# A change to a kernel

A Trainium2 kernel in raw Bass. Each change is traced through the code before it is run; then its result is given, and at the end why.

## The inputs

From the reference program:

~~~python
D_MODEL = 1024
BATCH = 1
SEQ = 256
DEPTH = 2
MLSTM_HEADS = 4
MLSTM_QK_DIM = 128
MLSTM_V_DIM = 256
MLSTM_CHUNK = 64
CONV_K = 4
SB_HEADS = 16
SB_HEAD_DIM = D_MODEL // SB_HEADS
Q_BLOCK = 128
N_EXPERTS = 64
TOP_K = 8
N_GROUPS = 8
TOPK_GROUPS = 4
EXPERT_FF = 128
SHARED_FF = 256
ROUTED_SCALE = 2.5
EPS = 1e-6
MLSTM_QK = MLSTM_HEADS * MLSTM_QK_DIM
MLSTM_V = MLSTM_HEADS * MLSTM_V_DIM
SB_WIDTH = SB_HEADS * SB_HEAD_DIM
IN_WIDTH = 2 * MLSTM_QK + 2 * MLSTM_V + 2 * MLSTM_HEADS + 3 * SB_WIDTH + 2 * D_MODEL
kernel_name = 'hybrid_mlstm_stickbreak_moe'
_drawn_inputs = setup_inputs
def setup_inputs(seed: int = 0) -> dict:
    key = jax.random.key(seed)
    ks = jax.random.split(key, 24)
    nrm = lambda k, shape, sc: jax.random.normal(k, shape, jnp.float32) * sc
    E, F, FS = N_EXPERTS, EXPERT_FF, SHARED_FF
    return {
        'x': nrm(ks[0], (BATCH, SEQ, D_MODEL), 1.0),
        'c': nrm(ks[1], (BATCH, D_MODEL), 1.0),
        'ada_w': nrm(ks[2], (DEPTH, D_MODEL, 6 * D_MODEL), 0.5 * D_MODEL ** -0.5),
        'ada_b': nrm(ks[3], (DEPTH, 6 * D_MODEL), 0.02),
        'norm1_w': 1.0 + nrm(ks[4], (DEPTH, D_MODEL), 0.05),
        'w_in': nrm(ks[5], (DEPTH, D_MODEL, IN_WIDTH), D_MODEL ** -0.5),
        'conv_w': nrm(ks[6], (DEPTH, CONV_K, 2 * MLSTM_QK), CONV_K ** -0.5),
        'conv_b': nrm(ks[7], (DEPTH, 2 * MLSTM_QK), 0.02),
        'm_igate_b': nrm(ks[8], (DEPTH, MLSTM_HEADS), 0.1),
        'm_fgate_b': 3.0 + nrm(ks[9], (DEPTH, MLSTM_HEADS), 0.5),
        'm_norm_w': 1.0 + nrm(ks[10], (DEPTH, MLSTM_V), 0.05),
        'w_proj_a': nrm(ks[11], (DEPTH, MLSTM_V, D_MODEL), MLSTM_V ** -0.5),
        'w_proj_b': nrm(ks[12], (DEPTH, SB_WIDTH, D_MODEL), SB_WIDTH ** -0.5),
        'w_out': nrm(ks[13], (DEPTH, D_MODEL, D_MODEL), D_MODEL ** -0.5),
        'norm2_w': 1.0 + nrm(ks[14], (DEPTH, D_MODEL), 0.05),
        'router_w': nrm(ks[15], (DEPTH, D_MODEL, E), D_MODEL ** -0.5),
        'router_b': nrm(ks[16], (DEPTH, E), 0.01),
        'w_gate': nrm(ks[17], (DEPTH, E, D_MODEL, F), D_MODEL ** -0.5),
        'w_up': nrm(ks[18], (DEPTH, E, D_MODEL, F), D_MODEL ** -0.5),
        'w_down': nrm(ks[19], (DEPTH, E, F, D_MODEL), F ** -0.5),
        'sh_gate': nrm(ks[20], (DEPTH, D_MODEL, FS), D_MODEL ** -0.5),
        'sh_up': nrm(ks[21], (DEPTH, D_MODEL, FS), D_MODEL ** -0.5),
        'sh_down': nrm(ks[22], (DEPTH, FS, D_MODEL), FS ** -0.5),
        'final_norm_w': 1.0 + nrm(ks[23], (D_MODEL,), 0.05),
    }
def setup_inputs(seed=0):
    import zlib
    import numpy as np
    out = dict(_drawn_inputs(seed))
    spreads = {}
    factors = {'conv_b': 4.56, 'm_igate_b': 64.0}
    for name, (base, spread) in spreads.items():
        noise = np.random.default_rng([zlib.crc32(name.encode()), seed]).standard_normal(out[name].shape)
        drawn = base * np.exp(spread * noise) if base else spread * noise
        out[name] = __import__('jax').numpy.asarray(drawn.astype(out[name].dtype))
    for name, factor in factors.items():
        out[name] = (out[name] * factor).astype(out[name].dtype)
    return out
~~~

## The kernel

This version passes the check below. Parts that the changes do not touch are left out, as marked.

~~~python
from contextlib import ExitStack
import concourse.bass as bass
from concourse import mybir
F32 = mybir.dt.float32
F32R = mybir.dt.float32r
ALU = mybir.AluOpType
ACT = mybir.ActivationFunctionType
AX = mybir.AxisListType
P = 128
EPS = 1e-6
ROUTED_SCALE = 2.5
TOP_K, TOPK_GROUPS, N_GROUPS = 8, 4, 8
RING = 4
AHEAD = RING - 1
MASKED = -1e30
FAR = 3e38
# ... lines 17 to 23 stand in the diff
def hold(eng, sem):
    eng.sem_inc(sem, 1)
class Steps:
    def __init__(self, eng, sem, per_layer):
        self.eng, self.sem, self.per_layer = eng, sem, per_layer
# ... lines 29 to 36 left out
    def link(self, ins):
        self.count(ins)
        self.wait_for(self.k)
def trunk(nc, x, c, ada_w, ada_b, norm1_w, w_in, conv_w, conv_b, m_igate_b, m_fgate_b, m_norm_w,
          w_proj_a, w_proj_b, w_out, norm2_w, router_w, router_b, w_gate, w_up, w_down,
          sh_gate, sh_up, sh_down, final_norm_w, gates_dram, out):
    _, T, D = x.shape
    L = ada_w.shape[0]
    TB, KB = T // P, D // P
    E, FF = w_gate.shape[1], w_gate.shape[3]
    H = m_igate_b.shape[1]
    QK = conv_w.shape[2] // (2 * H)
    V = w_proj_a.shape[1] // H
    DH = 64
    NPAIR = D // (2 * DH)
# ... lines 52 to 55 left out
    EG = E // N_GROUPS
    CAUSAL = T + P
    PAIRS_IT, SB_U = 4, 16
    SBQ = [1, 4, 8, 12]
    ML_U = 8
    PJ_U = 4
# ... lines 62 to 65 left out
    g_out = g_pj + KB // 2 * PJ_U // RING
    g_moe = g_out + 3
    g_post = g_moe + E * 3 // RING
    GL = g_post + 1
    NVAL = NPAIR // 2 + H
    with ExitStack() as ctx:
        def sb(name, shape, dt=F32):
            return ctx.enter_context(nc.sbuf_tensor(name, shape, dt))
        def sem(name):
            return ctx.enter_context(nc.semaphore(name))
        PS = ctx.enter_context(nc.psum_tensor("PS", [P, 8, 512], F32))
# ... lines 77 to 81 left out
        x_sb = sb("x_sb", [P, TB, D])
        h_hi = sb("h_hi", [P, KB, T], F32R)
        h_lo = sb("h_lo", [P, KB, T], F32R)
        hm_hi = sb("hm_hi", [P, KB, T], F32R)
        hm_lo = sb("hm_lo", [P, KB, T], F32R)
        hs_hi = sb("hs_hi", [P, KB, T], F32R)
# ... lines 88 to 98 stand in the diff
        sp_lo = sb("sp_lo", [P, 2, CAUSAL], F32R)
# ... lines 100 to 105 stand in the diff
        v_hi = sb("v_hi", [P, TB, VA], F32R)
        v_lo = sb("v_lo", [P, TB, VA], F32R)
        sv_hi = sb("sv_hi", [P, TB, 2 * P], F32R)
        sv_lo = sb("sv_lo", [P, TB, 2 * P], F32R)
        qk_pad = sb("qk_pad", [P, 2, NT - 1 + T])
        conv = sb("conv", [P, 2, T])
        sig = sb("sig", [P, 2, T])
        mo_sb = sb("mo_sb", [P, 2, T])
# ... lines 114 to 116 left out
        ident = sb("ident", [P, P])
        ident_r = sb("ident_r", [P, P], F32R)
        ones = sb("ones", [P, P])
        negmask = sb("negmask", [P, P], F32R)
        negtri = sb("negtri", [P, P], F32R)
        negones = sb("negones", [P, P], F32R)
# ... lines 123 to 126 left out
        NROW = NT * KB + 2 * KB
        par_rows = sb("par_rows", [NROW, P])
        par = sb("par", [P, NROW])
# ... lines 130 to 135 left out
        st = sb("st", [P, 8, 2])
        rb = sb("rb", [P, E])
        sc = sb("sc", [P, TB, E])
        sel = sb("sel", [P, TB, E])
        rep = sb("rep", [P, TB, E])
        gts = sb("gts", [P, TB, E])
        m8 = sb("m8", [P, TB, N_GROUPS, 8])
        gp = sb("gp", [P, TB, 16])
# ... lines 144 to 150 stand in the diff
        r_i, r_f, r_b, r_m, r_t, r_e = rows
        w_s0, w_s1 = M_sb, att[:].rearrange("p a b -> p (a b)")[:, 0:H * P].rearrange("p (h t) -> p h t", h=H)
        S_f, S_hi, S_lo = sp[:, 0, :], sp_hi[:, 0, :], sp_lo[:, 0, :]
# ... lines 154 to 170 left out
        adan_used = sem("adan_used")
# ... lines 172 to 178 stand in the diff
        h_ready = sem("h_ready")
# ... lines 180 to 189 left out
# ... lines 190 to 195 stand in the diff
        ln_ready = sem("ln_ready")
# ... lines 197 to 200 left out
        att_ready = sem("att_ready")
# ... lines 202 to 226 left out
        sg_ready = sem("sg_ready")
# ... lines 228 to 235 stand in the diff
        gT_stored = sem("gT_stored")
# ... lines 237 to 244 left out
        pool_held, pe_held, dve_held = sem("pool_held"), sem("pe_held"), sem("dve_held")
# ... lines 246 to 253 stand in the diff
            def load(src, g, i, width=1024):
                sp_e.wait_ge(lo_ready, g * RING + i + 1)
                sp_e.dma_start(raw[:, i % RING, 0:width].rearrange("p (k n) -> p k n", n=src.shape[-1]),
# ... lines 257 to 327 left out
        def _(pool):
# ... lines 329 to 385 left out
            with pool.Fori(0, L) as l:
# ... lines 387 to 401 left out
                load_small(g1_sb[:], ada_b[ds(l), 2 * D:3 * D].to_broadcast([P, D]))
                load_small(rb[:], router_b[ds(l), :].to_broadcast([P, E]))
# ... lines 404 to 409 stand in the diff
                hold(pool, pool_held)
# ... lines 411 to 414 left out
                pool.wait_ge(gT_ready, l * 1 + 1)
                hold(pool, pool_held)
                pool.dma_start(gates_dram, gT).then_inc(gT_stored, 16)
# ... lines 418 to 452 left out
        def _(act):
            act.wait_ge(c_loaded, 16)
            nc.scalar.activation(c_sb[:, 1, :], c_sb[:, 0, :], ACT.Sigmoid).then_inc(sig_ready, 1)
            def split(g, i, width=1024):
                act.wait_ge(unit_used, g * RING + i + 1)
                act.wait_ge(raw_loaded[i % RING], (g + i // RING + 1) * 16)
                nc.scalar.activation(w_hi[:, i % RING, 0:width], raw[:, i % RING, 0:width], ACT.Copy
# ... lines 460 to 483 stand in the diff
                act.wait_ge(row_v, l * 3 + 3)
                nc.scalar.activation(r_t, r_t, ACT.Exp, scale=-1.0).then_inc(row_a, 1)
# ... lines 486 to 488 left out
                nc.scalar.activation(r_e, r_e, ACT.Exp, scale=-1.0).then_inc(row_a, 1)
                with act.Fori(0, NPAIR // PAIRS_IT) as it:
                    gi = g + g_sb + it * (SB_U // RING)
# ... lines 492 to 499 stand in the diff
                        act.wait_ge(av_done, n + 1)
                        for a in range(2):
                            q = slice(a * DH, (a + 1) * DH)
                            nc.scalar.activation(hs_hi[q, ds(jj), :],
                                                 PS[q, 3:4, a * T:(a + 1) * T], ACT.Copy).then_inc(hshi_ready, 1)
                    def ga_part(i, jj, bank=2):
                        split(gi, i + AHEAD)
                        used(gi, i)
                        nc.scalar.activation(ga_sb[:, ds(jj), :], PS[:, bank:bank + 1, 0:T], ACT.Copy).then_inc(g_evac, 1)
                    for j in range(PAIRS_IT):
                        n, u = pr + j, SBQ[j]
# ... lines 511 to 518 stand in the diff
                            att_part(n - 1)
                        split(gi, u + 2 + AHEAD)
                        if j % 2:
                            used(gi, u + 2)
# ... lines 523 to 529 stand in the diff
                        act.wait_ge(ln_ready, n * 3 + 2)
                        nc.scalar.activation(zt[:], zt[:], ACT.Ln, bias=1.0).then_inc(ln_ready, 1)
# ... lines 532 to 534 left out
                    par2 = (PAIRS_IT - 1) % 2
# ... lines 536 to 543 left out
                for h in range(H):
                    nc.scalar.activation(w_s1[:, h, :], M_sb[:, h, P:T], ACT.Exp, bias=ucol[:, 1, h:h + 1],
                                         scale=-1.0).then_inc(w_ready, 1)
# ... lines 547 to 550 left out
                with act.Fori(0, H) as it:
# ... lines 552 to 576 left out
                    for t in range(TB):
                        nc.scalar.activation(hmn[:, t, :], PS[:, 4 + t, 0:V], ACT.Square, scale=st[:, 2, t:t + 1],
                                             accum_out=st[:, 3, t:t + 1]).then_inc(sq_ready, 1)
# ... lines 580 to 585 left out
                with act.Fori(0, KB // 2) as it:
                    gi = g + g_pj + it * (PJ_U // RING)
                    for b in range(2):
# ... lines 589 to 591 left out
                        nc.scalar.activation(sig[:, 0, :], ga_sb[:, ds(it * 2 + b), :].rearrange("p a t -> p (a t)"),
                                             ACT.Sigmoid).then_inc(sg_ready, 1)
                        nc.scalar.activation(sig[:, 1, :], gb_sb[:, ds(it * 2 + b), :].rearrange("p a t -> p (a t)"),
                                             ACT.Sigmoid).then_inc(sg_ready, 1)
                        split(gi, 2 * b + 2 + AHEAD)
                        act.wait_ge(yf_ready, n + 3)
                        nc.scalar.activation(h_hi[:, ds(it * 2 + b), :], y1.rearrange("p (a t) -> p a t", a=1),
# ... lines 599 to 609 stand in the diff
                    used(gi, i)
                    nc.scalar.activation(sig[:, par, :], PS[:, 6 + par, 0:T], ACT.Silu).then_inc(silu_ready, 1)
                    act.wait_ge(hid_full, n + 4)
                    nc.scalar.activation(hid_hi[:, par, :], conv[:, par, :], ACT.Copy).then_inc(hidhi_ready, 1)
                split(g + g_out, 11 + AHEAD)
                hidden(l * EV, 1, g + g_out, 11)
                with act.Fori(0, E // EXP_IT) as it:
                    gi = g + g_moe + it * 3
                    for e in range(EXP_IT):
                        split(gi, 3 * e + AHEAD)
                        split(gi, 3 * e + 1 + AHEAD)
                        hidden(l * EV + it * EXP_IT + (e + 1), e % 2, gi, 3 * e + 1)
# ... lines 622 to 629 stand in the diff
            link = steps.link
# ... lines 631 to 633 left out
            dve.sem_inc(yf_ready, 2)
# ... lines 635 to 640 stand in the diff
            v.tensor_tensor(cond[:], c_sb[:, 0, :], c_sb[:, 1, :], ALU.mult).then_inc(row_v, 1)
# ... lines 642 to 650 left out
            def split(g, i, width=1024):
                dve.wait_ge(hi_ready, g * RING + i + 1)
                s = i % RING
                v.tensor_tensor(w_lo[:, s, 0:width], raw[:, s, 0:width], w_hi[:, s, 0:width].bitcast(F32),
                                ALU.subtract).then_inc(lo_ready, 1)
            def used(g, i):
                dve.wait_ge(unit_used, g * RING + (i + 1 + RING))
            def rsqrt(a, y, t):
                link(v.tensor_scalar(y.bitcast(mybir.dt.int32), a.bitcast(mybir.dt.int32), -0.5, 1597463007.0,
                                     ALU.mult, ALU.add))
                for i in range(3):
                    link(v.scalar_tensor_tensor(t, y, -0.5, y, ALU.mult, ALU.mult))
# ... lines 663 to 676 stand in the diff
                        dve.wait_ge(h_ready, n * 4 + (b - 1))
# ... lines 678 to 697 left out
            with dve.Fori(0, L) as l:
# ... lines 699 to 728 left out
                with dve.Fori(0, NPAIR // PAIRS_IT) as it:
# ... lines 730 to 741 left out
                    for j in range(PAIRS_IT):
# ... lines 743 to 751 stand in the diff
                            att_part(n - 1)
                        split(gi, u + 2 + AHEAD)
                        if j % 2:
                            dve.wait_ge(vhi_ready, l * NVAL + it * (PAIRS_IT // 2) + (j // 2 + 1))
                            v.tensor_tensor(sv_lo[:].rearrange("p a b -> p (a b)"), PS[:, 1, :],
# ... lines 757 to 763 stand in the diff
                        dve.wait_ge(sphi_ready, n + 1)
                        v.tensor_tensor(sp_lo[:], sp[:], sp_hi[:].bitcast(F32), ALU.subtract).then_inc(splo_ready, 1)
# ... lines 766 to 783 left out
                with dve.Fori(0, H) as it:
# ... lines 785 to 808 left out
                    dve.wait_ge(sig_ready, n + 2)
# ... lines 810 to 816 stand in the diff
                                    v_hi[:, :, 0:V].bitcast(F32), ALU.subtract).then_inc(v_ready, 1)
# ... lines 818 to 863 left out
                with dve.Fori(0, KB // 2) as it:
                    gi = g + g_pj + it * (PJ_U // RING)
                    steps.at(l * ND + n_ada + it * 4)
                    for b in range(2):
# ... lines 868 to 875 left out
                        v.tensor_tensor(y1, y1, y2, ALU.add).then_inc(yf_ready, 1)
                        dve.wait_ge(yhi_ready, n + 1)
                        v.tensor_tensor(h_lo[:, ds(it * 2 + b), :], y1.rearrange("p (a t) -> p a t", a=1),
                                        h_hi[:, ds(it * 2 + b), :].bitcast(F32), ALU.subtract).then_inc(y_ready, 1)
                n_pj = n_ada + KB // 2 * 4
                steps.at(l * ND + n_pj)
# ... lines 882 to 903 stand in the diff
                    for q in range(N_GROUPS):
                        ins = v.max(m8[:, t, q, :], sel[:, t, q * EG:(q + 1) * EG])
# ... lines 906 to 917 left out
# ... lines 918 to 929 stand in the diff
                link(ins)
                hold(dve, dve_held)
# ... lines 932 to 942 left out
                def hidden(n, par, gate):
                    dve.wait_ge(silu_ready, n + 1)
                    ins = v.tensor_tensor(conv[:, par, :], sig[:, par, :], PS[:, 6 + par, T:2 * T], ALU.mult)
                    if gate is not None:
                        link(ins)
                        ins = v.tensor_tensor(conv[:, par, :], conv[:, par, :], gate_b[:, gate, :], ALU.mult)
                    ins.then_inc(hid_full, 1)
# ... lines 950 to 959 stand in the diff
                    steps.at(l * ND + n_moe + it * EXP_IT)
                    for e in range(EXP_IT):
                        split(gi, 3 * e + AHEAD)
                        split(gi, 3 * e + 1 + AHEAD)
                        if e % 2 == 0:
                            dve.wait_ge(gate_loaded[e // 2], (l * (E // EXP_IT) + it + 1) * 16)
                        hidden(l * EV + it * EXP_IT + (e + 1), e % 2, e)
                        split(gi, 3 * e + 2 + AHEAD)
                n_post = n_moe + E
# ... lines 969 to 977 stand in the diff
                                              h_full[:, h, :], ALU.add)
                        ins.then_inc(mix_added, 1)
                        dve.wait_ge(mix_added, l * 8 + (9 + 2 * t + h))
# ... lines 981 to 990 left out
        def _(pe):
            mm = nc.tensor.matmul
            pe.sem_inc(unit_used, RING)
            pe.wait_ge(consts, N_CONST)
            def three(out, a, b, start, stop, check=False):
# ... lines 996 to 1001 stand in the diff
                return [w[:, s, 0:nk * n].rearrange("p (k n) -> p k n", n=n) for w in (w_hi, w_lo)]
            def feat_major(g, i, out, rhs=None):
                w = unit(g, i, P)
                rh, rl = rhs or (h_hi, h_lo)
                for k in range(KB):
                    ins = three(out, (w[0][:, k, :], w[1][:, k, :]), (rh[:, k, :], rl[:, k, :]), k == 0, k == KB - 1)
                ins.then_inc(unit_used, 1)
            def token_major(g, i, q):
                w = unit(g, i, V, 4)
                for t in range(TB):
                    for k in range(4):
                        kk = 4 * q + k
                        ins = three(PS[:, 1, t * V:(t + 1) * V],
                                    (h_hi[:, kk, t * P:(t + 1) * P], h_lo[:, kk, t * P:(t + 1) * P]),
                                    (w[0][:, k, :], w[1][:, k, :]), kk == 0 and t == 0, kk == KB - 1)
# ... lines 1017 to 1026 stand in the diff
                for k in range(KB):
                    ins = mm(PS[:, bank, out_col + k:out_col + k + 1], ada_acc[:, off + k:off + D:KB], ones[:, 0:1],
# ... lines 1029 to 1035 left out
            with pe.Fori(0, L) as l:
# ... lines 1037 to 1045 left out
                for a in range(2):
                    for k in range(KB):
                        if a == 0 and k % 2 == 0:
                            pe.wait_ge(h_ready, l * 8 + (k // 2 + 1))
# ... lines 1050 to 1053 left out
                with pe.Fori(0, NPAIR // PAIRS_IT) as it:
                    gi = g + g_sb + it * (SB_U // RING)
# ... lines 1056 to 1092 stand in the diff
                        feat_major(gi, u, PS[:, 0, 0:T])
                        feat_major(gi, u + 1, PS[:, 0, T:2 * T])
# ... lines 1095 to 1119 left out
                with pe.Fori(0, H) as it:
# ... lines 1121 to 1125 left out
                    token_major(gi, 3, 0)
# ... lines 1127 to 1136 stand in the diff
                    pe.wait_ge(s_ready, n + 2)
                    pe.wait_ge(g_ready, l * 2 + 1)
                    for t in range(TB):
                        for s in range(t + 1):
                            col = t * P if s == 0 else T
# ... lines 1142 to 1164 left out
                for i in range(8):
# ... lines 1166 to 1168 left out
                    for t in range(TB):
                        bank = (6 if i < 4 else 0) + t
                        for k in range(2):
# ... lines 1172 to 1187 stand in the diff
                    feat_major(g, i + 1, PS[:, 6 + par, T:2 * T])
                def down(g, i, n, par, stop=False):
                    w = unit(g, i, 512, 2)
                    pe.wait_ge(hid_ready, n + 1)
                    for t in range(TB):
                        for h in range(2):
# ... lines 1194 to 1216 stand in the diff
        "w_proj_a", "w_proj_b", "w_out", "norm2_w", "router_w", "router_b", "w_gate", "w_up", "w_down",
# ... lines 1218 to 1235 left out
~~~

## The check

Each version is built for the chip and then run in the instruction-level simulator with its race detector on. The run must end, and the outputs must be finite and agree with the reference within bounds. A version can fail by a data race, a semaphore race, a deadlock, NaN or inf, wrong values, a read of memory that it has not written, or a refusal by the build. The simulator fills memory that was never written with NaN and refuses most reads of bytes that still belong to an earlier tile. The race detector takes semaphore waits and drains, with what follows from them, as order. Queue order serves between TensorE's matmuls and transposes, except in the row-tile case below; on another engine it does not order a compute instruction's write after an earlier compute instruction's read, whatever the distance. It also counts as data races, when nothing orders them, two engines on one PSUM bank and 32-partition quadrant, reads included; two matmuls from different row tiles of one tiling mode into one bank and quadrant; and two Pool instructions in which different Q7 cores both read or both write the same 16 partitions, the cores being counted from each operand's start partition. A wait on an engine's compute instruction covers its earlier compute instructions. Most reads of SBUF or PSUM bytes last written under another tensor's name are refused, padding included.

## Change 1, to the kernel above

~~~diff
--- before.py
+++ after.py
@@ -17,7 +17,7 @@
 N_SMALL = 11
 N_CONST = 17
 N_HEAD = 22
-STEPS = 227
+STEPS = 230
 LEXP = "natural_log_exp_and_others"
 def ds(i, n=1):
     return bass.ds(i, n)
@@ -88,11 +88,12 @@
         hs_lo = sb("hs_lo", [P, KB, T], F32R)
         ga_sb = sb("ga_sb", [P, KB, T])
         gb_sb = sb("gb_sb", [P, KB, T])
-        xn = ga_sb[:].rearrange("p a b -> p (a b)").rearrange("p (t d) -> p t d", t=TB)
+        squares = ga_sb[:].rearrange("p a b -> p (a b)").rearrange("p (t d) -> p t d", t=TB)
         g1_sb = sb("g1_sb", [P, D])
         g2_sb = sb("g2_sb", [P, D])
         ada0_raw = [ada_raw[:, 0, :], ada_raw[:, 1, :], gb_sb[:].rearrange("p a b -> p (a b)")]
         h_full = gb_sb[:, 0:4, :].rearrange("p (a b) t -> p a (b t)", a=2)
+        qz_hi, qz_lo = hm_hi[:, 0:2, :], hm_lo[:, 0:2, :]
         zt = sb("zt", [P, 2, CAUSAL])
         sp = sb("sp", [P, 2, CAUSAL])
         sp_hi = sb("sp_hi", [P, 2, CAUSAL], F32R)
@@ -100,6 +101,8 @@
         att = sb("att", [P, 2, CAUSAL])
         att_hi = sb("att_hi", [P, 2, CAUSAL], F32R)
         att_lo = sb("att_lo", [P, 2, CAUSAL], F32R)
+        ztf, spf, spf_hi, spf_lo, attf, attf_hi, attf_lo = [w[:].rearrange("p a b -> p (a b)") for w in (
+            zt, sp, sp_hi, sp_lo, att, att_hi, att_lo)]
         qk_hi = sb("qk_hi", [P, 2, T], F32R)
         qk_lo = sb("qk_lo", [P, 2, T], F32R)
         VA = V + 2
@@ -144,7 +147,8 @@
         gr = sb("gr", [P, TB, 16])
         t8 = sb("t8", [P, TB, 8])
         gm = sb("gm", [P, 2, TB, N_GROUPS])
-        gT = mo_sb[0:E, 0, :]
+        gT, scT = mo_sb[0:E, 0, :], mo_sb[0:E, 1, :]
+        diag = sig[:, :, 0:P]
         row_keep = [conv[0:H, 0, :], conv[0:H, 1, :], mo_sb[0:H, 1, :]]
         rows = [sp[0:H, 0, 0:T], att[0:H, 0, 0:T], sp[0:H, 1, 0:T], att[0:H, 1, 0:T],
                 zt[0:H, 0, 0:T], zt[0:H, 1, 0:T]]
@@ -172,7 +176,7 @@
         g2_loaded = sem("g2_loaded")
         consts = sem("consts")
         ss_done = sem("ss_done")
-        xn_ready = sem("xn_ready")
+        diag_ready = sem("diag_ready")
         tr_done = sem("tr_done")
         hf_ready = sem("hf_ready")
         hhi_ready = sem("hhi_ready")
@@ -190,6 +194,7 @@
         g_ready = sem("g_ready")
         qkhi_ready = sem("qkhi_ready")
         qk_ready = sem("qk_ready")
+        q_zeroed = sem("q_zeroed")
         vhi_ready = sem("vhi_ready")
         v_ready = sem("v_ready")
         z_done = sem("z_done")
@@ -228,8 +233,10 @@
         yf_ready = sem("yf_ready")
         yhi_ready = sem("yhi_ready")
         y_ready = sem("y_ready")
+        bank_done = sem("bank_done")
         mix_added = sem("mix_added")
         rt_ready = sem("rt_ready")
+        sc_turned = sem("sc_turned")
         gts_ready = sem("gts_ready")
         gt_done = sem("gt_done")
         gT_ready = sem("gT_ready")
@@ -246,8 +253,10 @@
         EV = E + 2
         ND = STEPS
         block = ctx.enter_context(nc.Block())
-        def dram_rows(w, l):
-            return w[ds(l)].rearrange("o a b -> (o a) b")
+        BY_ROWS = [(0, 0), (0, 1), (1, 0), (1, 1)]
+        BY_HALVES = [(0, 0), (1, 0), (0, 1), (1, 1)]
+        def scores_bank(par):
+            return PS[:, 4 + 2 * par:6 + 2 * par, :].rearrange("p a b -> p (a b)")[:, 0:2 * CAUSAL]
         @block.sync
         def _(sp_e):
             sp_e.dma_start(x_sb[:], x.rearrange("o (t p) d -> p (o t) d", p=P)).then_inc(x_loaded, 16)
@@ -404,6 +413,8 @@
                 assert len(small) == N_SMALL
                 pool.wait_ge(mix_added, l * 8 + 4)
                 hold(pool, pool_held)
+                for w in (qz_hi, qz_lo):
+                    nc.gpsimd.memset(w.bitcast(F32), 0.0).then_inc(q_zeroed, 1)
                 pool.dma_start(g2_sb[:], ada_b[ds(l), 5 * D:6 * D].to_broadcast([P, D])).then_inc(g2_loaded, 16)
                 conditioning(l, 1)
                 pool.wait_ge(w_ready, l * (2 * H) + 2 * H)
@@ -460,24 +471,23 @@
                                      ).then_inc(hi_ready, 1)
             def used(g, i):
                 act.wait_ge(unit_used, g * RING + (i + 1 + RING))
-            def norm_in(n, whole=None):
-                for t in range(TB):
-                    if whole:
-                        act.wait_ge(mix_added, whole[t])
-                    nc.scalar.activation(xn[:, t, :], x_sb[:, t, :], ACT.Square,
-                                         accum_out=st[:, 0, t:t + 1]).then_inc(ss_done, 1)
+            def norm_in(order, whole):
+                for t, h in order:
+                    act.wait_ge(mix_added, whole)
+                    whole = whole + 1
+                    nc.scalar.activation(squares[:, t, h * 512:(h + 1) * 512], x_sb[:, t, h * 512:(h + 1) * 512],
+                                         ACT.Square, accum_out=st[:, h, t:t + 1]).then_inc(ss_done, 1)
             def norm_hi(n):
                 for b in range(4):
                     act.wait_ge(hf_ready, n * 4 + (b + 1))
                     nc.scalar.activation(h_hi[:, 2 * b:2 * b + 2, :], h_full[:, b % 2, :].rearrange(
                         "p (k t) -> p k t", t=T), ACT.Copy).then_inc(hhi_ready, 1)
-            act.wait_ge(mix_added, 4)
             with act.Fori(0, L) as l:
                 g = l * GL
                 split(g, 0, 2 * H * KB)
                 split(g, 1)
                 split(g, 2)
-                norm_in(l * 2, [l * 8 + 2, l * 8 + 4])
+                norm_in(BY_ROWS, l * 8 + 1)
                 norm_hi(l * 2)
                 split(g, 3)
                 nc.scalar.preload_act_table_set(LEXP)
@@ -492,8 +502,7 @@
                     pr = l * NPAIR + it * PAIRS_IT
                     def att_part(n):
                         act.wait_ge(l_done, n + 1)
-                        zb = PS[:, 4 + 2 * par2:6 + 2 * par2, 0:CAUSAL]
-                        nc.scalar.activation(att[:], zb, ACT.Exp).then_inc(att_ready, 1)
+                        nc.scalar.activation(attf, scores_bank(par2), ACT.Exp).then_inc(att_ready, 1)
                         act.wait_ge(att_ready, n + 1)
                         nc.scalar.activation(att_hi[:], att[:], ACT.Copy).then_inc(atthi_ready, 1)
                     def av_part(n, jj):
@@ -511,8 +520,10 @@
                         split(gi, u + AHEAD)
                         split(gi, u + 1 + AHEAD)
                         used(gi, u + 1)
-                        nc.scalar.activation(qk_hi[:, 0, :], PS[:, 0, 0:T], ACT.Copy, scale=DH ** -0.5
-                                             ).then_inc(qkhi_ready, 1)
+                        act.wait_ge(q_zeroed, l * 2 + 2)
+                        for a in range(2):
+                            q = slice(a * DH, (a + 1) * DH)
+                            nc.scalar.activation(qz_hi[q, a, :], PS[q, 0, 0:T], ACT.Copy, scale=DH ** -0.5)
                         nc.scalar.activation(qk_hi[:, 1, :], PS[:, 0, T:2 * T], ACT.Copy).then_inc(qkhi_ready, 1)
                         if j:
                             par2 = (j - 1) % 2
@@ -523,7 +534,7 @@
                             nc.scalar.activation(sv_hi[:].rearrange("p a b -> p (a b)"), PS[:, 1, :], ACT.Copy
                                                  ).then_inc(vhi_ready, 1)
                         act.wait_ge(z_done, n + 1)
-                        nc.scalar.activation(zt[:], PS[:, 4 + 2 * (j % 2):6 + 2 * (j % 2), 0:CAUSAL], ACT.Abs
+                        nc.scalar.activation(ztf, scores_bank(j % 2), ACT.Abs
                                              ).then_inc(ln_ready, 1)
                         act.wait_ge(ln_ready, n * 3 + 1)
                         nc.scalar.activation(zt[:], zt[:], ACT.Exp, scale=-1.0).then_inc(ln_ready, 1)
@@ -599,11 +610,11 @@
                                              ACT.Copy).then_inc(yhi_ready, 1)
                 for i in range(8):
                     split(g + g_out, i + 1 + AHEAD, E * KB if i + 1 + AHEAD == 9 else 1024)
+                norm_in(BY_HALVES, l * 8 + 5)
                 split(g + g_out, 9 + AHEAD)
-                norm_in(l * 2 + 1, [l * 8 + 7, l * 8 + 8])
                 norm_hi(l * 2 + 1)
                 used(g + g_out, 9)
-                nc.scalar.activation(sc[:], PS[:, 4, 0:TB * E].rearrange("p (t e) -> p t e", e=E), ACT.Sigmoid
+                nc.scalar.activation(scT, PS[0:E, 4, 0:T], ACT.Sigmoid
                                      ).then_inc(rt_ready, 1)
                 split(g + g_out, 10 + AHEAD)
                 def hidden(n, par, gi, i):
@@ -622,8 +633,7 @@
                         split(gi, 3 * e + 2 + AHEAD)
                 split(g + g_post, AHEAD)
                 hidden(l * EV + (E + 1), 0, g + g_post, 1)
-            act.wait_ge(mix_added, L * 8 + 4)
-            norm_in(L * 2)
+            norm_in(BY_ROWS, L * 8 + 1)
         @block.vector
         def _(dve):
             steps = Steps(dve, dve_step, ND)
@@ -635,6 +645,7 @@
             dve.sem_inc(hm_ready, 1)
             dve.sem_inc(y_ready, 1)
             dve.sem_inc(hid_full, 3)
+            dve.wait_ge(consts, N_CONST)
             dve.wait_ge(x_loaded, 16)
             dve.sem_inc(mix_added, 4)
             dve.wait_ge(sig_ready, 1)
@@ -663,14 +674,15 @@
                     link(v.tensor_tensor(t, t, a, ALU.mult))
                     link(v.scalar_tensor_tensor(a if i == 2 else y, t, 1.5, y, ALU.add, ALU.mult))
             def rstd(n):
-                dve.wait_ge(ss_done, n * 2 + 2)
-                link(v.tensor_scalar(st[:, 1, :], st[:, 0, :], 1.0 / D, EPS, ALU.mult, ALU.add))
+                dve.wait_ge(ss_done, n * 4 + 4)
+                link(v.tensor_tensor(st[:, 1, :], st[:, 0, :], st[:, 1, :], ALU.add))
+                link(v.tensor_scalar(st[:, 1, :], st[:, 1, :], 1.0 / D, EPS, ALU.mult, ALU.add))
                 rsqrt(st[:, 1, :], st[:, 7, :], st[:, 6, :])
             def norm(n):
                 rstd(n)
                 for t in range(TB):
-                    v.tensor_scalar(xn[:, t, :], x_sb[:, t, :], st[:, 1, t:t + 1], None, ALU.mult
-                                    ).then_inc(xn_ready, 1)
+                    v.tensor_scalar(diag[:, t, :], ident[:], st[:, 1, t:t + 1], None, ALU.mult
+                                    ).then_inc(diag_ready, 1)
             def modulated(n, which):
                 def full(b):
                     if b >= 2:
@@ -743,9 +755,12 @@
                         n, u = pr + j, SBQ[j]
                         split(gi, u + AHEAD)
                         split(gi, u + 1 + AHEAD)
-                        dve.wait_ge(qkhi_ready, l * (2 * NPAIR + H) + (it * (2 * PAIRS_IT) + 2 * j) + 2)
-                        v.scalar_tensor_tensor(qk_lo[:, 0, :], PS[:, 0, 0:T], DH ** -0.5, qk_hi[:, 0, :].bitcast(F32),
-                                               ALU.mult, ALU.subtract)
+                        dve.wait_ge(qkhi_ready, l * (NPAIR + H) + it * PAIRS_IT + (j + 1))
+                        dve.wait_ge(q_zeroed, l * 2 + 2)
+                        for a in range(2):
+                            q = slice(a * DH, (a + 1) * DH)
+                            v.scalar_tensor_tensor(qz_lo[q, a, :], PS[q, 0, 0:T], DH ** -0.5,
+                                                   qz_hi[q, a, :].bitcast(F32), ALU.mult, ALU.subtract)
                         v.tensor_tensor(qk_lo[:, 1, :], PS[:, 0, T:2 * T], qk_hi[:, 1, :].bitcast(F32),
                                         ALU.subtract).then_inc(qk_ready, 1)
                         if j:
@@ -757,7 +772,7 @@
                                             sv_hi[:].rearrange("p a b -> p (a b)").bitcast(F32),
                                             ALU.subtract).then_inc(v_ready, 1)
                         dve.wait_ge(ln_ready, n * 3 + 3)
-                        v.scalar_tensor_tensor(sp[:], PS[:, 4 + 2 * (j % 2):6 + 2 * (j % 2), 0:CAUSAL], 0.0, zt[:],
+                        v.scalar_tensor_tensor(spf, scores_bank(j % 2), 0.0, ztf,
                                                ALU.max, ALU.add).then_inc(sp_ready, 1)
                         dve.wait_ge(sp_ready, n + 1)
                         v.tensor_copy(sp_hi[:], sp[:]).then_inc(sphi_ready, 1)
@@ -810,7 +825,7 @@
                     link(v.scalar_tensor_tensor(conv[:, 0, :], conv[:, 0, :], QK ** -0.5, sig[:, 0, :],
                                                 ALU.mult, ALU.mult))
                     v.tensor_tensor(conv[:, 1, :], conv[:, 1, :], sig[:, 1, :], ALU.mult).then_inc(qkf_ready, 1)
-                    dve.wait_ge(qkhi_ready, l * (2 * NPAIR + H) + it + (2 * NPAIR + 1))
+                    dve.wait_ge(qkhi_ready, l * (NPAIR + H) + it + (NPAIR + 1))
                     v.tensor_tensor(qk_lo[:], conv[:], qk_hi[:].bitcast(F32), ALU.subtract).then_inc(qk_ready, 1)
                     dve.wait_ge(vhi_ready, l * NVAL + it + (NPAIR // 2 + 1))
                     v.tensor_tensor(v_lo[:, :, 0:V], PS[:, 1, :].rearrange("p (a v) -> p a v", v=V),
@@ -882,22 +897,26 @@
                 for i in range(8):
                     split(g + g_out, i + 1 + AHEAD, E * KB if i + 1 + AHEAD == 9 else 1024)
                     if i % 4 == 3:
-                        used(g + g_out, i + 1)
                         h = i // 4
                         for t in range(TB):
+                            if t == 0:
+                                dve.wait_ge(bank_done, l * 5 + (h + 1))
+                            else:
+                                used(g + g_out, i + 1)
                             bank = (6 if h == 0 else 0) + t
                             link(v.tensor_tensor(h_full[:, t, :], PS[:, bank, :], g1_sb[:, h * 512:(h + 1) * 512],
                                                  ALU.mult))
                             v.tensor_tensor(x_sb[:, t, h * 512:(h + 1) * 512], x_sb[:, t, h * 512:(h + 1) * 512],
                                             h_full[:, t, :], ALU.add).then_inc(mix_added, 1)
                             dve.wait_ge(mix_added, l * 8 + (5 + 2 * h + t))
+                norm(l * 2 + 1)
                 split(g + g_out, 9 + AHEAD)
-                norm(l * 2 + 1)
                 modulated(l * 2 + 1, 1)
                 split(g + g_out, 10 + AHEAD)
-                dve.wait_ge(rt_ready, l * 1 + 1)
+                dve.wait_ge(sc_turned, l * 1 + 1)
+                v.tensor_copy(sc[:].rearrange("p t e -> p (t e)"), PS[:, 5, 0:TB * E])
                 for t in range(TB):
-                    ins = v.tensor_tensor(sel[:, t, :], sc[:, t, :], rb[:], ALU.add)
+                    ins = v.tensor_tensor(sel[:, t, :], PS[:, 5, t * E:(t + 1) * E], rb[:], ALU.add)
                 link(ins)
                 hold(dve, dve_held)
                 for t in range(TB):
@@ -918,12 +937,12 @@
                 link(ins)
                 link(v.tensor_tensor(gm[:, 0, :, :], gr[:, :, 0:N_GROUPS], gp[:, :, 0:N_GROUPS], ALU.not_equal))
                 link(v.tensor_scalar(gm[:, 1, :, :], gm[:, 0, :, :], -1.0, -MASKED, ALU.add, ALU.mult))
-                for t in range(TB):
-                    for q in range(N_GROUPS):
-                        e = slice(q * EG, (q + 1) * EG)
-                        ins = v.tensor_scalar(sel[:, t, e], sel[:, t, e], gm[:, 0, t, q:q + 1], gm[:, 1, t, q:q + 1],
-                                              ALU.mult, ALU.add)
-                link(ins)
+                by_group = sel[:].rearrange("p t (q e) -> p (t q) e", e=EG)
+                def each(i):
+                    return gm[:, i, :, :].rearrange("p t (q o) -> p (t q) o", o=1).to_broadcast([P, TB * N_GROUPS, EG])
+                link(v.tensor_tensor(by_group, by_group, each(0), ALU.mult))
+                link(v.tensor_tensor(by_group, by_group, each(1), ALU.add))
+                split(g + g_out, 11 + AHEAD)
                 hold(dve, dve_held)
                 for t in range(TB):
                     ins = v.max(t8[:, t, :], sel[:, t, :])
@@ -950,10 +969,9 @@
                     dve.wait_ge(hidhi_ready, n + 1)
                     v.tensor_tensor(hid_lo[:, par, :], conv[:, par, :], hid_hi[:, par, :].bitcast(F32),
                                     ALU.subtract).then_inc(hid_ready, 1)
-                split(g + g_out, 11 + AHEAD)
                 hidden(l * EV, 1, None)
                 dve.wait_ge(gt_done, l * 1 + 1)
-                v.tensor_copy(gT, PS[0:E, 5, 0:T]).then_inc(gT_ready, 1)
+                v.tensor_copy(gT, PS[0:E, 4, 0:T]).then_inc(gT_ready, 1)
                 n_moe = n_pj + steps.k
                 with dve.Fori(0, E // EXP_IT) as it:
                     gi = g + g_moe + it * 3
@@ -969,9 +987,12 @@
                 steps.at(l * ND + n_post)
                 split(g + g_post, AHEAD)
                 hidden(l * EV + (E + 1), 0, None)
-                used(g + g_post, 3)
                 for t in range(TB):
                     for h in range(2):
+                        if 2 * t + h < 3:
+                            dve.wait_ge(bank_done, l * 5 + (2 * t + h + 3))
+                        else:
+                            used(g + g_post, 3)
                         link(v.tensor_tensor(h_full[:, h, :], PS[:, 2 * t + h, :], g2_sb[:, h * 512:(h + 1) * 512],
                                              ALU.mult))
                         ins = v.tensor_tensor(x_sb[:, t, h * 512:(h + 1) * 512], x_sb[:, t, h * 512:(h + 1) * 512],
@@ -996,6 +1017,10 @@
                 mm(out, a[0], b[0], start=start, stop=False, skip_group_check=True)
                 mm(out, a[0], b[1], start=False, stop=False, skip_group_check=True)
                 return mm(out, a[1], b[0], start=False, stop=stop, skip_group_check=True)
+            def two(w):
+                return w.rearrange("p (a t) -> p a t", a=2)
+            def twice(w):
+                return w.to_broadcast([w.shape[0], 2, w.shape[2]])
             def unit(g, i, n, nk=KB):
                 pe.wait_ge(lo_ready, g * RING + (i + 1 + RING))
                 s = i % RING
@@ -1017,10 +1042,11 @@
                 ins.then_inc(unit_used, 1)
             def turn(n):
                 for t in range(TB):
-                    pe.wait_ge(xn_ready, n * 2 + (t + 1))
+                    pe.wait_ge(diag_ready, n * 2 + (t + 1))
                     for k in range(KB):
                         col = (k % 2) * T + t * P
-                        ins = nc.tensor.transpose(PS[:, k // 2, col:col + P], xn[:, t, k:D:KB], ident[:])
+                        ins = mm(PS[:, k // 2, col:col + P], x_sb[:, t, k:D:KB], diag[:, t, :], start=True, stop=True,
+                                 skip_group_check=True)
                         if t == 1 and k % 2:
                             ins.then_inc(tr_done, 1)
             def ones_cols(off, out_col, bank):
@@ -1056,37 +1082,32 @@
                     pr = l * NPAIR + it * PAIRS_IT
                     def scores(n, j):
                         pe.wait_ge(qk_ready, l * (NPAIR + H) + (it * PAIRS_IT + j) + 1)
-                        for a in range(2):
-                            q = slice(a * DH, (a + 1) * DH)
-                            bank = 4 + 2 * (j % 2) + a
-                            for s in range(TB):
-                                o = PS[:, bank, s * T:s * T + T - s * P]
-                                three(o, (qk_hi[q, 1, s * P:(s + 1) * P], qk_lo[q, 1, s * P:(s + 1) * P]),
-                                      (qk_hi[q, 0, s * P:T], qk_lo[q, 0, s * P:T]), s == 0, False)
-                                ins = mm(PS[:, bank, s * T:s * T + P], ident_r[:], negmask[:], start=False, stop=False,
-                                         skip_group_check=True)
+                        o0, o1 = PS[:, 4 + 2 * (j % 2), :], PS[:, 5 + 2 * (j % 2), :]
+                        three(o0, (qk_hi[:, 1, 0:P], qk_lo[:, 1, 0:P]), (qz_hi, qz_lo), True, False)
+                        three(two(o1[:, 0:T]), (qk_hi[:, 1, P:T], qk_lo[:, 1, P:T]),
+                              (qz_hi[:, :, P:T], qz_lo[:, :, P:T]), True, False)
+                        for o in (two(o0)[:, :, 0:P], two(o1[:, 0:T])):
+                            ins = mm(o, ident_r[:], twice(negmask[:].rearrange("p (a t) -> p a t", a=1)), start=False,
+                                     stop=False, skip_group_check=True)
                         ins.then_inc(z_done, 1)
                     def sums(n, j):
                         pe.wait_ge(splo_ready, n + 1)
-                        for a in range(2):
-                            bank = 4 + 2 * (j % 2) + a
-                            for w in (sp_hi, sp_lo):
-                                mm(PS[:, bank, 0:T], negtri[:], w[:, a, 0:T], start=False, stop=False, skip_group_check=True)
-                                mm(PS[:, bank, T:CAUSAL], negtri[:], w[:, a, T:CAUSAL], start=False, stop=False,
-                                   skip_group_check=True)
-                                ins = mm(PS[:, bank, P:T], negones[:], w[:, a, T:CAUSAL], start=False, stop=w is sp_lo,
-                                         skip_group_check=True)
+                        o0, o1 = PS[:, 4 + 2 * (j % 2), :], PS[:, 5 + 2 * (j % 2), :]
+                        for w in (spf_hi, spf_lo):
+                            mm(o0, negtri[:], w[:, 0:2 * T], start=False, stop=False, skip_group_check=True)
+                            mm(two(o0)[:, :, P:T], negones[:], two(w[:, 2 * T:2 * CAUSAL]), start=False,
+                               stop=w is spf_lo, skip_group_check=True)
+                            ins = mm(o1[:, 0:T], negtri[:], w[:, 2 * T:2 * CAUSAL], start=False, stop=w is spf_lo,
+                                     skip_group_check=True)
                         ins.then_inc(l_done, 1)
                     def values(n, j):
                         pe.wait_ge(v_ready, l * NVAL + it * (PAIRS_IT // 2) + (j // 2 + 1))
                         pe.wait_ge(attlo_ready, n + 1)
                         f = slice(j % 2 * P, (j % 2 + 1) * P)
-                        for a in range(2):
-                            o = PS[:, 3, a * T:(a + 1) * T]
-                            three(o, (sv_hi[:, 0, f], sv_lo[:, 0, f]),
-                                  (att_hi[:, a, 0:T], att_lo[:, a, 0:T]), True, False)
-                            ins = three(o[:, P:T], (sv_hi[:, 1, f], sv_lo[:, 1, f]),
-                                        (att_hi[:, a, T:CAUSAL], att_lo[:, a, T:CAUSAL]), False, True)
+                        o = PS[:, 3, :]
+                        three(o, (sv_hi[:, 0, f], sv_lo[:, 0, f]), (attf_hi[:, 0:2 * T], attf_lo[:, 0:2 * T]), True, False)
+                        ins = three(two(o)[:, :, P:T], (sv_hi[:, 1, f], sv_lo[:, 1, f]),
+                                    (two(attf_hi[:, 2 * T:2 * CAUSAL]), two(attf_lo[:, 2 * T:2 * CAUSAL])), False, True)
                         ins.then_inc(av_done, 1)
                     for j in range(PAIRS_IT):
                         n, u = pr + j, SBQ[j]
@@ -1127,10 +1148,10 @@
                     token_major(gi, 4, 1)
                     feat_major(gi, 5, PS[:, 2, 0:T])
                     pe.wait_ge(qk_ready, l * (NPAIR + H) + it + (NPAIR + 1))
-                    for s in range(TB):
-                        b = slice(s * P, (s + 1) * P)
-                        ins = three(PS[:, 3, s * T:s * T + T - s * P], (qk_hi[:, 1, b], qk_lo[:, 1, b]),
-                                    (qk_hi[:, 0, s * P:T], qk_lo[:, 0, s * P:T]), True, True)
+                    three(PS[:, 3, 0:T], (qk_hi[:, 1, 0:P], qk_lo[:, 1, 0:P]), (qk_hi[:, 0, :], qk_lo[:, 0, :]),
+                          True, False)
+                    ins = three(two(PS[:, 3, T:2 * T]), (qk_hi[:, 1, P:T], qk_lo[:, 1, P:T]),
+                                (twice(qk_hi[:, 0:1, P:T]), twice(qk_lo[:, 0:1, P:T])), False, True)
                     ins.then_inc(s_done, 1)
                     feat_major(gi, 6, PS[:, 2, T:2 * T])
                     pe.wait_ge(v_ready, l * NVAL + it + (NPAIR // 2 + 1))
@@ -1172,16 +1193,16 @@
                             kk = 2 * q + k
                             ins = three(PS[:, bank, :], (h_hi[:, kk, t * P:(t + 1) * P], h_lo[:, kk, t * P:(t + 1) * P]),
                                         (w[0][:, k, :], w[1][:, k, :]), kk == 0, kk == KB - 1)
+                        if q == 3 and t == 0:
+                            ins.then_inc(bank_done, 1)
                     ins.then_inc(unit_used, 1)
                 turn(l * 2 + 1)
                 w = unit(g + g_out, 9, E)
-                for t in range(TB):
-                    for k in range(KB):
-                        if t == 0 and k % 2 == 0:
-                            pe.wait_ge(h_ready, l * 8 + (k // 2 + 5))
-                        ins = three(PS[:, 4, t * E:(t + 1) * E],
-                                    (h_hi[:, k, t * P:(t + 1) * P], h_lo[:, k, t * P:(t + 1) * P]),
-                                    (w[0][:, k, :], w[1][:, k, :]), k == 0, k == KB - 1)
+                for k in range(KB):
+                    if k % 2 == 0:
+                        pe.wait_ge(h_ready, l * 8 + (k // 2 + 5))
+                    ins = three(PS[0:E, 4, 0:T], (w[0][:, k, :], w[1][:, k, :]), (h_hi[:, k, :], h_lo[:, k, :]),
+                                k == 0, k == KB - 1)
                 ins.then_inc(unit_used, 1)
                 def hidden(g, i, par):
                     feat_major(g, i, PS[:, 6 + par, 0:T])
@@ -1194,23 +1215,31 @@
                             ins = three(PS[:, 2 * t + h, :],
                                         (hid_hi[:, par, t * P:(t + 1) * P], hid_lo[:, par, t * P:(t + 1) * P]),
                                         (w[0][:, h, :], w[1][:, h, :]), False, stop)
+                            if stop and 2 * t + h < 3:
+                                ins.then_inc(bank_done, 1)
                     ins.then_inc(unit_used, 1)
                     return ins
-                hidden(g + g_out, 10, 1)
+                feat_major(g + g_out, 10, PS[:, 7, 0:T])
+                pe.wait_ge(rt_ready, l * 1 + 1)
+                hold(pe, pe_held)
+                for t in range(TB):
+                    ins = nc.tensor.transpose(PS[:, 5, t * E:(t + 1) * E], scT[:, t * P:(t + 1) * P], ident[0:E, 0:E])
+                ins.then_inc(sc_turned, 1)
+                feat_major(g + g_out, 11, PS[:, 7, T:2 * T])
+                hidden(g + g_moe, 0, 0)
                 for b in range(4):
                     mm(PS[:, b, :], zeros_r[:], h_hi[:, 0:2, :].rearrange("p a b -> p (a b)"), start=True, stop=False,
                        skip_group_check=True)
                 pe.wait_ge(gts_ready, l * 1 + 1)
                 hold(pe, pe_held)
                 for t in range(TB):
-                    ins = nc.tensor.transpose(PS[0:E, 5, t * P:(t + 1) * P], gts[:, t, :], ident[:])
+                    ins = nc.tensor.transpose(PS[0:E, 4, t * P:(t + 1) * P], gts[:, t, :], ident[:])
                 ins.then_inc(gt_done, 1)
                 with pe.Fori(0, E // EXP_IT) as it:
                     gi = g + g_moe + it * 3
                     for e in range(EXP_IT):
-                        hidden(gi, 3 * e, e % 2)
                         down(gi, 3 * e + 2, l * EV + it * EXP_IT + e, 1 - e % 2)
-                hidden(g + g_post, 0, 0)
+                        hidden(gi, 3 * e + 3, 1 - e % 2)
                 down(g + g_post, 2, l * EV + E, 1)
                 down(g + g_post, 3, l * EV + (E + 1), 0, True)
 _INS = ["x", "c", "ada_w", "ada_b", "norm1_w", "w_in", "conv_w", "conv_b", "m_igate_b", "m_fgate_b", "m_norm_w",
~~~

### Trace

1. Hunks in order.
- `STEPS` 227 to 230.
- `xn` renamed `squares`; `qz_hi/qz_lo` view `hm_hi/hm_lo[:, 0:2, :]`; flat views; `scT` in `mo_sb[0:E, 1, :]`; `diag` in `sig`.
- Semaphores `diag_ready`, `q_zeroed`, `bank_done`, `sc_turned`; `scores_bank`.
- Pool: two memsets of qz.
- ACT: half-wise `norm_in`, q into `qz_hi`, sigmoid into `scT`.
- DVE: `rstd`, `diag`, `qz_lo`, `bank_done` waits, copy from bank 5, broadcast masking, a moved `split`, `gT` from bank 4.
- PE: `turn` by matmul, merged scores/sums/values, router transposed, expert loop rotated.

2. `STEPS`. `rstd` gains one link and runs twice a layer: +2. Masking goes from one link to two: +1. The `sc` copy is not linked. 227+3 = 230.

3. Pool memsets. They follow `pool.wait_ge(mix_added, l * 8 + 4)`. For l=1, 12 comes after all of layer 0, so the projection's reads of `hm_hi/hm_lo` are over. The two tensors differ, each core stays on its own partitions, and the names are those of the later readers. ACT and DVE wait `q_zeroed >= l*2+2`: 2, then 4. PE reads the zero halves after `qk_ready`, which DVE raises behind that wait. The operand is an F32 bitcast of an F32R tensor that PE later reads as F32R; on whether that is refused, the Trainium skill does not say. This stays open.

4. qz rewrites. Pair j=1 writes `qz_hi` after `used(gi, u + 1)`. ACT has by then passed `z_done >= n` for pair 0, so `scores(0)` has finished reading. DVE's `qz_lo` write follows `qkhi_ready`, one increment per pair now: layer 0 gives 1..8, heads 9..12, layer 1 starts at 13 = 12+0+1. That increment sits on ACT's last copy and covers the two q copies, so ACT has left bank 0 before DVE enters. The SBUF input `qz_hi[q]` and the PSUM input start on the same partition, 0 or 64.

5. `norm_in` against `mix_added`. Values 1..4 are initial, 5..8 come as (h0,t0),(h0,t1),(h1,t0),(h1,t1), which is `BY_HALVES` in (t,h). 9..12 come as t outer, h inner, which is `BY_ROWS` from l*8+1 = 9. The final call waits 17..20. `ss_done` is 4 per norm, and `n*4+4` matches. The first four come from one `sem_inc(mix_added, 4)`, a single increment that meets waits 1..4 together.

6. `st`. ACT now writes `st[:, 1, t]`, which DVE's `diag` op read earlier. For norm 1 ACT first waits `mix_added >= 5`, a later DVE instruction, which covers those reads. In DVE the add is linked, and `rsqrt` ends linked before `diag` reads.

7. `squares` is `ga_sb`. The mid-layer write waits `mix_added >= 5`, which follows `bank_done` from the out projection, itself after `y_ready`, itself after the sigmoids reading `ga_sb`. Lines 868 to 875 with the `sg_ready` wait are left out. `ga_part` writes come after PE's `turn`, hence after `ss_done`.

8. `diag` in `sig`. Earlier readers of `sig` are DVE ops followed by linked steps; earlier writers are ACT ops covered by `ss_done`. PE reads `diag`; the next ACT write of `sig` follows `used(gi, i)` on a later matmul. `turn` reads `x_sb` directly: ordered through `ss_done` after all four adds; the next `x_sb` write waits on later PE increments. Bank 0 and 1 reads by DVE precede `diag_ready`. Both operands are F32, K=128, and each matmul overwrites its own columns with `start=True`, which clears bits but keeps data.

9. Score layout. Flat columns: 0:512 block s=0 (head a, 256 each), 512:768 block s=1 in the next bank. `scores_bank` reads 768 contiguous columns, all written: `o0` whole, `o1[:, 0:T]`. One `start` per bank. Mask lands on t in 0:128 of each head in `o0` and on both halves of `o1`. `negones` adds block 1 sums into `two(o0)[:, :, P:T]`. `values` starts once over the whole of bank 3. In the mLSTM scores, the second group has `start=False` on columns 256:512, whose bits the first `start` cleared, so it overwrites. The broadcast moving operand has step 0; legality is not stated in the Trainium skill.

10. `bank_done`, five per layer: i=3 gives 1, i=7 gives 2, final `down` gives 3,4,5. The definition of `q` is left out. DVE reads bank 6 while PE writes 7, bank 0 while PE writes 1, and banks 0,1,2 one behind PE. Different banks each time. The increments sit on matmuls separate from the `unit_used` one.

11. Router. PE writes `PS[0:E, 4, 0:T]`; ACT reads after `used(g + g_out, 9)`; PE transposes `scT` after `rt_ready` into bank 5; DVE reads after `sc_turned`. `sc` is written by an unlinked copy, but `link(ins)` on the following adds covers it. `gts` transposes into bank 4 follow `rt_ready` and `gts_ready`. `scT` shares bytes with `row_keep[2]`, used much earlier; its lines are left out.

12. Ring progress with the rotated PE order. Unit index k from `g_out`: `split` of k needs unit k−4 used. PE needs 12 and 13 before `gts_ready`. ACT splits 12 before `norm_hi` (needs unit 8, `ones`/ada unit, lines left out), 13 after the sigmoid, 14 after that (needs 10). DVE splits 12, 13 before `sc_turned`, and 14 mid-routing, needing unit 10 only, which PE finishes before `rt_ready`. No cycle.

13. Does `split(9 + AHEAD)` after `norm_in` block? It needs unit 8; ACT `split(11)` and DVE `split(11)` precede the second-half adds and need unit 7. Same dependencies as before, with the norm earlier.

14. Expert loop. PE: hidden moe(0,1) into bank 6, then e=0: `down(2, n=0, par 1)`, `hidden(3, par 1)` into bank 7. `down` waits `hid_ready >= 1`, so ACT and DVE have left bank 7. e=1: `down(n=1, par 0)` then bank 6. Last trip: e=3 gives `hidden(gi, 12, 0)` = `g_post` units 0,1 in bank 6, as before. The first bank 6 write is now earlier than `gts_ready`; its previous DVE reads precede `diag_ready`. The zeroing of banks 0..3 follows `h_ready` 8. DVE's expert 0 needs `gate_loaded`, after `gT_ready`, after `gt_done`, all before PE's loop blocks. Unit order is unchanged: 0,1,2,3,4,5. DVE copies `gT` after `hidden(l*EV)`, which needs ACT `split(14)` and unit 11: available.

15. Masking. `each(i)` merges (t q) of contiguous `gm`; both inputs start at partition 0; multiply then add equals the old fused op.

16. Weighing. No printed line gives a race, a cycle or a wrong count. The riskiest new access is PE reading the Pool-zeroed halves of `qz_hi/qz_lo`, closed by `dve.wait_ge(q_zeroed, l * 2 + 2)` ahead of `qk_ready`. Remaining doubts are build legality of the bitcast memset and step-0 operands, and the left-out mLSTM writes to `hm`. The version is expected to pass.

Verdict before the run: it passes the check (chance of passing: 66 in 100).

### Result

The version passed the check.

## Why change 1 passed

A near version failed with a data race:

~~~text
PsumBankConflict: PSUM bank conflict (core 0): PE WRITE(PS) and the earlier PE WRITE(PS) both use PSUM bank 4, partitions 0-31, and nothing orders them: the earlier instruction is PE instruction #156 and engine PE is only synchronized with PE instructions through #129. PSUM collision: two Tensor Engine matmuls from different row tiles (stationary operands at SBUF partitions 0 and 64, tiling mode 64x128) write the same PSUM bank quadrant (partitions 0-127 and 0-127) without ordering. The PE array runs different row tiles of one tiling mode concurrently; on trn2 this is NRT error 1004 (PSUM_COLLISION) at 4 or more fp32 columns per matmul and silently wrong sums at 1-2 columns.
[cut]
~~~

From that version to this one (the hunks that bear on the fault; 2 others are left out):

~~~diff
--- before.py
+++ after.py
@@ -94,4 +94,5 @@
         ada0_raw = [ada_raw[:, 0, :], ada_raw[:, 1, :], gb_sb[:].rearrange("p a b -> p (a b)")]
         h_full = gb_sb[:, 0:4, :].rearrange("p (a b) t -> p a (b t)", a=2)
+        qz_hi, qz_lo = hm_hi[:, 0:2, :], hm_lo[:, 0:2, :]
         zt = sb("zt", [P, 2, CAUSAL])
         sp = sb("sp", [P, 2, CAUSAL])
@@ -412,4 +414,6 @@
                 pool.wait_ge(mix_added, l * 8 + 4)
                 hold(pool, pool_held)
+                for w in (qz_hi, qz_lo):
+                    nc.gpsimd.memset(w.bitcast(F32), 0.0).then_inc(q_zeroed, 1)
                 pool.dma_start(g2_sb[:], ada_b[ds(l), 5 * D:6 * D].to_broadcast([P, D])).then_inc(g2_loaded, 16)
                 conditioning(l, 1)
@@ -517,6 +521,8 @@
                         split(gi, u + 1 + AHEAD)
                         used(gi, u + 1)
-                        nc.scalar.activation(qk_hi[:, 0, :], PS[:, 0, 0:T], ACT.Copy, scale=DH ** -0.5
-                                             ).then_inc(qkhi_ready, 1)
+                        act.wait_ge(q_zeroed, l * 2 + 2)
+                        for a in range(2):
+                            q = slice(a * DH, (a + 1) * DH)
+                            nc.scalar.activation(qz_hi[q, a, :], PS[q, 0, 0:T], ACT.Copy, scale=DH ** -0.5)
                         nc.scalar.activation(qk_hi[:, 1, :], PS[:, 0, T:2 * T], ACT.Copy).then_inc(qkhi_ready, 1)
                         if j:
@@ -750,7 +756,10 @@
                         split(gi, u + AHEAD)
                         split(gi, u + 1 + AHEAD)
-                        dve.wait_ge(qkhi_ready, l * (2 * NPAIR + H) + (it * (2 * PAIRS_IT) + 2 * j) + 2)
-                        v.scalar_tensor_tensor(qk_lo[:, 0, :], PS[:, 0, 0:T], DH ** -0.5, qk_hi[:, 0, :].bitcast(F32),
-                                               ALU.mult, ALU.subtract)
+                        dve.wait_ge(qkhi_ready, l * (NPAIR + H) + it * PAIRS_IT + (j + 1))
+                        dve.wait_ge(q_zeroed, l * 2 + 2)
+                        for a in range(2):
+                            q = slice(a * DH, (a + 1) * DH)
+                            v.scalar_tensor_tensor(qz_lo[q, a, :], PS[q, 0, 0:T], DH ** -0.5,
+                                                   qz_hi[q, a, :].bitcast(F32), ALU.mult, ALU.subtract)
                         v.tensor_tensor(qk_lo[:, 1, :], PS[:, 0, T:2 * T], qk_hi[:, 1, :].bitcast(F32),
                                         ALU.subtract).then_inc(qk_ready, 1)
@@ -1075,10 +1084,7 @@
                         pe.wait_ge(qk_ready, l * (NPAIR + H) + (it * PAIRS_IT + j) + 1)
                         o0, o1 = PS[:, 4 + 2 * (j % 2), :], PS[:, 5 + 2 * (j % 2), :]
-                        for a in range(2):
-                            q = slice(a * DH, (a + 1) * DH)
-                            three(o0[:, a * T:(a + 1) * T], (qk_hi[q, 1, 0:P], qk_lo[q, 1, 0:P]),
-                                  (qk_hi[q, 0, :], qk_lo[q, 0, :]), a == 0, False)
-                            three(two(o1)[:, :, a * P:(a + 1) * P], (qk_hi[q, 1, P:T], qk_lo[q, 1, P:T]),
-                                  (twice(qk_hi[q, 0:1, P:T]), twice(qk_lo[q, 0:1, P:T])), a == 0, False)
+                        three(o0, (qk_hi[:, 1, 0:P], qk_lo[:, 1, 0:P]), (qz_hi, qz_lo), True, False)
+                        three(two(o1[:, 0:T]), (qk_hi[:, 1, P:T], qk_lo[:, 1, P:T]),
+                              (qz_hi[:, :, P:T], qz_lo[:, :, P:T]), True, False)
                         for o in (two(o0)[:, :, 0:P], two(o1[:, 0:T])):
                             ins = mm(o, ident_r[:], twice(negmask[:].rearrange("p (a t) -> p a t", a=1)), start=False,
~~~

The merged score matmuls in `scores` are where the near version broke, because both heads of a pair now share one PSUM bank. The message states the rule, and the Trainium skill's page "PSUM — Partial Sum Buffer" agrees: different row tiles may not write the same bank at once, and software must keep them apart.

The near version looped over `a` with stationary operands `qk_hi[q, 1, 0:P]`, 64 partitions starting at 0 and then at 64, both writing `o0`, bank 4 for j=0. That fits the message: "stationary operands at SBUF partitions 0 and 64, tiling mode 64x128", bank 4. The message names PE #156 as the earlier instruction, so it is an a=0 matmul into `o0`; the later one is an a=1 matmul. The kernel before the change had the same `qk_hi[q, ...]` operands and was protected by `bank = 4 + 2 * (j % 2) + a`, one bank per head.

This version uses `three(o0, (qk_hi[:, 1, 0:P], qk_lo[:, 1, 0:P]), (qz_hi, qz_lo), True, False)`. All 128 partitions form a single row tile, so queue order serves. The heads stay separate because `qz_hi[q, a, :]` holds head a in only 64 partitions and the memsets zero the other 64. `act.wait_ge(q_zeroed, l * 2 + 2)` and its DVE twin order the zeroing first. A chip run: not run.

The trace in hindsight. The forecast held on semaphore and bank counts, but never raised the row-tile rule: step 9 checked the score layout without asking whether both heads in one bank come from one row tile. Step 16 named the zeroed halves, the right lines, for ordering only.

Step 13 is false in "Same dependencies as before": the first `x_sb` add now waits `bank_done >= l*5+1` where `used(g + g_out, i + 1)` stood.

Step 12 is false in calling unit 8 a `ones`/ada unit: DVE's `used(g + g_out, i + 1)` at i=7 shows that it is the last unit of the out projection.

Steps 7, 8, 10, 11 and 12 rested on left-out lines; step 3's last read of `hm_hi` also lay in unprinted code. The pass settles, for the build and simulator alone, the bitcast memset (step 3) and the step-0 moving operands (step 9).

To carry over. When matmul outputs of several heads are packed into one PSUM bank and quadrant, check the start partition and partition count of each stationary operand: 64-partition operands at 0 and 64 are different row tiles and, in one tiling mode, need separate banks or quadrants, or an order. A full 128-partition matmul against a zero-padded moving operand avoids this, provided the zeroing is ordered before the other writes and reads of that buffer.
